# A change to a kernel

A Trainium2 kernel in Tile. Each change is traced through the code before it is run; then its result is given, and at the end why.

## The inputs

From the reference program:

~~~python
D_MODEL = 1024
BATCH = 1
SEQ = 256
DEPTH = 1
CHUNK = 64
N_MOD = 6
EPS = 1e-6
M_HEADS = 4
M_QK_DIM = 128
M_V_DIM = 256
M_QK_WIDTH = M_HEADS * M_QK_DIM
M_V_WIDTH = M_HEADS * M_V_DIM
CONV_WIDTH = 4
A_HEADS = 8
Q_LORA = 384
KV_LORA = 256
QK_NOPE = 128
QK_ROPE = 64
V_HEAD = 128
A_V_WIDTH = A_HEADS * V_HEAD
ROPE_THETA = 10000.0
Q_BLOCK = 128
N_BRANCHES = 2
IN_SIZES = (M_QK_WIDTH, M_QK_WIDTH, M_V_WIDTH, M_V_WIDTH, M_HEADS, M_HEADS,
            Q_LORA, KV_LORA, QK_ROPE, N_BRANCHES * D_MODEL)
D_IN = sum(IN_SIZES)
IN_SPLIT_POINTS = tuple(sum(IN_SIZES[:i + 1]) for i in range(len(IN_SIZES) - 1))
N_GROUPS = 4
EXPERTS_PER_GROUP = 8
N_EXPERTS = N_GROUPS * EXPERTS_PER_GROUP
TOP_K = 2
D_EXPERT = 256
MOE_BLOCK = 128
HEAD_DIM = 64
BLOCK_Q = 128
RMS_EPS = 1e-6
NEG_INF = -1e30
TINY = 1e-30
FOX_HEADS = 4
FORGET_BIAS_INIT = 3.0
DIL_WINDOWS = (128, 512, 2048)
DIL_RATES = (1, 4, 16)
DIL_HEADS_PER_GROUP = 2
NSA_HEADS = 6
NSA_KV_GROUPS = 2
NSA_SEL_TOPK = 8
def setup_inputs(seed=0):
    out = dict(first_inputs(seed))
    for name, value in second_inputs(seed + 1).items():
        if name != "x":
            out[name + "_2"] = value
    return out
def setup_inputs(seed=0):
    import zlib
    import numpy as np
    out = dict(_drawn_inputs(seed))
    spreads = {}
    factors = {'mod_b': 3.111,
     'norm1_g': 8.0,
     'conv_b': 8.0,
     'igate_b': 8.0,
     'fgate_b': 6.259,
     'q_norm_g': 8.0,
     'kv_norm_g': 8.0,
     'norm2_g': 5.02,
     'b_group': 8.0,
     'b_router': 8.0,
     'norm1_g_2': 6.038,
     'cmp_pe_2': 8.0,
     'norm2_g_2': 3.609,
     'conv_b_2': 5.184,
     'final_g_2': 2.786}
    for name, (base, spread) in spreads.items():
        noise = np.random.default_rng([zlib.crc32(name.encode()), seed]).standard_normal(out[name].shape)
        drawn = base * np.exp(spread * noise) if base else spread * noise
        out[name] = __import__('jax').numpy.asarray(drawn.astype(out[name].dtype))
    for name, factor in factors.items():
        out[name] = (out[name] * factor).astype(out[name].dtype)
    return out
~~~

## The kernel

This version passes the check below. Parts that the changes do not touch are left out, as marked.

~~~python
import numpy as np
from contextlib import ExitStack
import concourse.bass as bass
import concourse.tile as tile
from concourse import mybir
import concourse._compat as _compat
def _quiet(msg, *args, **kwargs):
    pass
_compat.warn_once_per_call_stack = _quiet
_compat.log.warn_once_per_call_stack = _quiet
F32 = mybir.dt.float32
F32R = mybir.dt.float32r
I32 = mybir.dt.int32
AF = mybir.ActivationFunctionType
OP = mybir.AluOpType
AX = mybir.AxisListType
PSUM = bass.MemoryType.PSUM
P = 128
T = 256
D = 1024
KD = D // P
EPS = 1e-6
BIG = -1e30
TINY = 1e-30
# ... lines 25 to 33 stand in the diff
PUMP0 = 2
PUMP1 = 1
PUMP = 1
LATE = 2
CAT = 4
SPLIT = 512
# ... lines 40 to 45 left out
def _cols(w, parts):
    return np.concatenate([w[:, a:b] for a, b in parts], axis=1)
def _tiles(w):
    K, N = w.shape
    return w.reshape(K // P, P, N // P, P).transpose(2, 1, 0, 3).reshape(N // P, P, K)
def _kblk(w, kb):
    K, N = w.shape
    return w.reshape(K // (P * kb), kb, P, N).transpose(0, 2, 1, 3).reshape(K // (P * kb), P, kb * N)
def _pad(w, n):
    return _kblk(np.concatenate([w, np.zeros((w.shape[0], n - w.shape[1]), w.dtype)], axis=1), KD)[0]
def _col(v):
    return v.reshape(-1, P).T
def _group(t, n):
    a, p, f = t.shape
    return t.reshape(a // n, n, p, f).transpose(0, 2, 1, 3).reshape(a // n, p, n * f)
COLS = {}
ROWS = {}
def _layout(parts, where):
    at = 0
# ... lines 65 to 68 left out
def tables():
# ... lines 70 to 101 left out
    for q, tt in enumerate((t0, t1)):
        out2.append((f"cval{q}", np.tile((ends <= tt).astype(f), (1, 6))))
    out2.append(("hsel", np.stack([(i // NCMP == h).astype(f) for h in range(6)], axis=1)))
    return tuple([(n, np.ascontiguousarray(a, dtype=f)) for n, a in o] for o in (first, out, tri, trig, out2))
def arrange(x, c, mod_w, mod_b, norm1_g, w_in, conv_w, conv_b, igate_b, fgate_b, q_norm_g, kv_norm_g,
# ... lines 107 to 112 left out
    at = dict(q=0, k=512, v=1024, o=2048, i=3072, f=3076, cq=3080, ckv=3464, kr=3720, g=3784)
    kr, kr1, kr2 = (at["kr"], at["kr"] + 64), (at["kr"], at["kr"] + 32), (at["kr"] + 32, at["kr"] + 64)
    p1 = _cols(w1, [(3080, 3464), (3464, 3720), kr, kr2, kr1, (0, 1024)])
    a = {}
    a["xT"] = x[0].reshape(T, KD, P).transpose(2, 1, 0).reshape(P, KD * T)
    half = np.concatenate([np.r_[512 * j:512 * j + 512, 1024 + 512 * j:1536 + 512 * j] for j in range(2)])
    a["mod0"] = mod_w[0][:, half].reshape(4, 2, P, 2, 1024).transpose(3, 0, 2, 1, 4).reshape(8, P, 2048)
    a["mod1"] = mod_w[0][:, 2048:4096].reshape(KD, P, 2048)
    a["mod2"] = mod_w[0][:, 4096:].reshape(4, 2, P, 2, 1024).transpose(3, 0, 2, 1, 4).reshape(8, P, 2048)
# ... lines 122 to 124 left out
    a["win_og"] = _group(_tiles(_cols(w1, [(2048, 3072), (3784, 5832)])), 2)
    uq = w_uq[0].reshape(384, 8, 192)
    rope = uq[:, :, 128:]
    a["uq"] = _group(_tiles(np.concatenate([
        uq[:, :, :128].reshape(384, 1024), rope.reshape(384, 512),
        np.concatenate([rope[:, :, 32:], rope[:, :, :32]], axis=2).reshape(384, 512)], axis=1)), 4)
    ukv = w_ukv[0].reshape(256, 8, 256)
    a["uk"] = _group(_tiles(ukv[:, :, :128].reshape(256, 1024)), 8)
    a["uv"] = _kblk(ukv[:, :, 128:].reshape(256, 1024), 2)
    bm, ba = _tiles(w_branch_m[0]), _tiles(w_branch_a[0])
# ... lines 135 to 142 stand in the diff
    acols = [(S["kc"], S["kc"] + 256), (S["qa"], S["qa"] + 512), (S["qb"], S["qb"] + 768)] + qc + [
        (S["ksl"], S["ksl"] + 128), (S["kwn"], S["kwn"] + 128), (S["g"], S["g"] + 3072)]
    tl = _tiles(_cols(w2, acols))
# ... lines 146 to 152 left out
    for n, w in (("ck1", cmp_k_w1_2), ("cv1", cmp_v_w1_2)):
        a[n] = w[0].reshape(2, 8, P, 256).transpose(0, 2, 1, 3).reshape(2, P, 2048)
    pc = w_pc_2[0].reshape(6, 64, D)
# ... lines 156 to 160 left out
    a["dn"] = _kblk(w_down_2[0], 2)
    sm = [("n2", _col(norm2_g[0])), ("cw", np.concatenate([_col(conv_w[0, j]) for j in range(4)], axis=1)),
          ("cb", _col(conv_b[0])), ("qg", _col(q_norm_g[0])), ("kvg", _col(kv_norm_g[0])),
          ("fg", _col(final_norm_g)), ("n12", _col(norm1_g_2[0])), ("n22", _col(norm2_g_2[0])), ("b2", _col(bcol2)),
          ("pe", cmp_pe_2[0].reshape(16, P).T),
# ... lines 166 to 186 left out
class Prog:
    def __init__(self, tc, I, O):
        self.tc, self.nc, self.I, self.O = tc, tc.nc, I, O
        self.where, self.rwhere = {}, {}
    def pool(self, es, name, bufs, side="left", space=None):
        kw = dict(name=name, bufs=bufs, reuse_waits="tile")
        if space is not None:
            kw["space"] = space
        else:
            kw["side"] = side
        return es.enter_context(self.tc.tile_pool(**kw))
# ... lines 198 to 200 left out
    def co(self, name, a=0, n=None):
        at, w = COLS[name]
        return self.where[name][:, at + a:at + a + (w - a if n is None else n)]
    def ro(self, name, a=0, n=None):
        at, w = ROWS[name]
        return self.rwhere[name][:, at + a:at + a + (w - a if n is None else n)]
# ... lines 207 to 212 left out
    def rows(self, pool, name, names, queue=None):
        n = self.I[name].shape[1]
        t = pool.tile([P, n], F32, name=name, tag=name)
# ... lines 216 to 235 stand in the diff
        hi = self.spl.tile([P, SPLIT], F32R, name="whi", tag="whi")[:, :F]
        lo = self.spl.tile([P, SPLIT], F32R, name="wlo", tag="wlo")[:, :F]
        nc.scalar.copy(hi, src)
        nc.vector.tensor_tensor(out=lo, in0=src, in1=hi.bitcast(F32), op=OP.subtract)
        return hi, lo
    def tile_a(self, src, act, outs):
        K = src.shape[-1] // P
        ah, al = act
        mm = self.nc.tensor.matmul
        where = {k: (out, k == k0, k == k1 - 1) for out, k0, k1 in outs for k in range(k0, k1)}
        for h0 in range(0, K, SPLIT // P):
            ks = range(h0, min(K, h0 + SPLIT // P))
            hi, lo = self.split(src[:, h0 * P:(ks[-1] + 1) * P])
            for k in ks:
                out, first, last = where[k]
                s = slice((k - h0) * P, (k - h0 + 1) * P)
                mm(out, hi[:, s], ah[:, k], start=first, stop=False)
                mm(out, hi[:, s], al[:, k], start=False, stop=False)
            for k in ks:
                out, first, last = where[k]
                s = slice((k - h0) * P, (k - h0 + 1) * P)
                mm(out, lo[:, s], ah[:, k], start=False, stop=last)
    def tile_b(self, src, N, act, k0, outs, first, last):
        mm = self.nc.tensor.matmul
        ah, al = act
        kb = src.shape[-1] // N
        step = max(1, SPLIT // N)
        for j in range(0, kb, step):
            n = min(step, kb - j)
            hi, lo = self.split(src[:, j * N:(j + n) * N])
# ... lines 266 to 283 left out
        for _ in range(3):
# ... lines 285 to 288 left out
    def sumsq1(self, ps, src, i, n, tmp, scale=1.0):
# ... lines 290 to 292 left out
        nc.scalar.activation(sq, src, AF.Square, scale=scale)
        j = 32 * (i % nt)
        nc.tensor.matmul(ps[j:j + 32, :T], self.co("ones", 0, 32), sq, start=i < nt, stop=i >= n - nt)
    def sumsq(self, ps, src, ks, tmp, scale=None):
# ... lines 297 to 299 left out
    def sumcol(self, ps, parts, col, tmp):
        nc = self.nc
        sb = []
        for part, nt, n in parts:
            sb.append(tmp.tile([P, T], F32, name="sqs", tag="x", bufs=5))
            nc.scalar.copy(sb[-1][:32 * nt], part[:32 * nt, :T])
        for i, (part, nt, n) in enumerate(parts):
# ... lines 307 to 309 left out
        for i, (part, nt, n) in enumerate(parts):
            s = slice(2 * i, 2 * i + 2)
            nc.vector.tensor_scalar(out=col[:, s], in0=ps[:, s], scalar1=float(n * EPS), scalar2=None, op0=OP.add)
    def few(self, src, w, width, n, psum, tmp):
        nc = self.nc
        nt = P // width
        part = psum("m", 1)
# ... lines 317 to 328 left out
            self.nc.tensor.matmul(ps[:, q * P:(q + 1) * P], col[:, q:q + 1].to_broadcast([P, P]), self.co("ident"),
                                  start=True, stop=True)
    def norm(self, out, src, ks, tmp, psum):
        part = psum("m", 1)
# ... lines 333 to 340 left out
        mm = self.nc.tensor.matmul
# ... lines 342 to 361 left out
    def turn(self, Pn, ps, out):
        nc = self.nc
        for j in range(3):
            s = slice(j * P, (j + 1) * P)
            nc.tensor.transpose(ps[:, s], Pn[:, s], self.co("ident"))
        nc.scalar.copy(out, ps[:, 0:384])
    def pv(self, out, v0, v1, PT, first=True, last=True):
        mm = self.nc.tensor.matmul
        mm(out[:, 0:256], v0, PT[:, 0:256], start=first, stop=False)
        mm(out[:, 128:256], v1, PT[:, 256:384], start=False, stop=last)
    def run(self, stop=None):
        tc, nc, I = self.tc, self.nc, self.I
        v, a, g, te = nc.vector, nc.scalar, nc.gpsimd, nc.tensor
        es = ExitStack()
        with es:
            keep = self.pool(es, "keep", 1)
            xT = keep.tile([P, KD, T], F32, name="xT")
            self.const(keep, "first", ["c", "modb", "n1"], nc.sync)
            nc.sync.dma_start(xT, I["xT"].rearrange("p (k t) -> p k t", k=KD))
# ... lines 381 to 389 stand in the diff
                self.dump("x1", xT)
# ... lines 391 to 397 stand in the diff
            self.block2()
    def mod(self, t0, W, src, psum, pool, load=None):
# ... lines 400 to 402 left out
        for ch in range(KD // kb):
            w = (load or self.load)(src(ch))
# ... lines 405 to 412 left out
    def modcols(self, ps, t0, W, psum, pool):
        nc = self.nc
        row = pool.tile([P, 512], F32, name="mrow", tag="yf", bufs=1)
        nc.scalar.copy(row[:, :W], ps[:, :W])
        nq = W // P
        tmp = psum("md", 1)
        for q in range(nq):
            nc.tensor.transpose(tmp[:, q * P:(q + 1) * P], row[:, q * P:(q + 1) * P], self.co("ident"))
# ... lines 421 to 424 left out
    def pump(self, n=1):
        while n and self.later:
            try:
                next(self.later[0])
                n -= 1
            except StopIteration:
                self.later.pop(0)
    def mixer(self, em):
        tc, nc, I = self.tc, self.nc, self.I
        v, a, g, te = nc.vector, nc.scalar, nc.gpsimd, nc.tensor
        mm = te.matmul
        xT, modc, cols = self.xT, self.modc, self.cols
        with ExitStack() as eo:
# ... lines 438 to 440 left out
            pb = self.pool(em2, "pb", 1, "right")
            ps = self.pool(eo, "ps1", 1, space=PSUM)
            def psum(tag, bufs):
                return ps.tile([P, 512], F32, name="ps_" + tag, tag=tag, bufs=bufs)
# ... lines 445 to 448 left out
            with ExitStack() as ei:
                pa = self.pool(ei, "pa", 1)
                tm = self.pool(ei, "tm", 2)
                hf, vaT, om, conv = [pa.tile([P, KD, T], F32, name=n) for n in ("hf", "va", "om", "conv")]
# ... lines 453 to 462 left out
                ac = cols[:, 0:8]
# ... lines 464 to 496 left out
                parts = [psum("s", 2) for _ in range(2)]
                groups = ((0, 3, "qg"), (3, 2, "kvg"))
                cn = act("cn")
                def win_a(ch):
# ... lines 501 to 512 left out
                    for j in range(2):
# ... lines 514 to 530 left out
                        else:
# ... lines 532 to 540 left out
                            th = tm.tile([P, T], F32, name="th", tag="x", bufs=5)
# ... lines 542 to 616 left out
                for hd in range(8):
# ... lines 618 to 624 left out
                    PT = tm.tile([P, 384], F32, name="PT", tag="PT")
# ... lines 626 to 653 left out
                cm = self.co("cmask").unsqueeze(1).to_broadcast([P, 2, P])
# ... lines 655 to 670 left out
                for ch in range(4):
                    w = self.load(I["win_og"][ch])
                    pp = psum("a", 2)
                    for j in range(2):
                        self.pump(PUMP)
                        self.tile_a(w[:, j * 1024:(j + 1) * 1024], h, [(pp[:, j * T:(j + 1) * T], 0, KD)])
                    a.activation(om[:, 2 * ch:2 * ch + 2], pp.rearrange("p (j t) -> p j t", j=2), AF.Tanh, scale=0.5)
                ym = act("ym")
                for hd in range(4):
                    self.pump(PUMP)
# ... lines 681 to 684 left out
                    for q, s in enumerate((slice(0, 128), slice(128, 384))):
# ... lines 686 to 690 left out
                    for q, s in enumerate((slice(0, 128), slice(128, 384))):
                        v.tensor_scalar(out=Pn[:, s], in0=Pn[:, s], scalar1=c[:, q:q + 1], scalar2=0.5, op0=OP.mult, op1=OP.mult)
                    PT = tm.tile([P, 384], F32, name="PT", tag="PT")
                    self.turn(Pn, psum("t", 1), PT)
                    yp = psum("y", 1)
                    for m in range(2):
                        hs = slice(hd * 256 + m * P, hd * 256 + (m + 1) * P)
                        self.pv(yp[:, m * T:(m + 1) * T], vm[:, 0, hs], vm[:, 1, hs], PT)
                    yf = tm.tile([P, 2, T], F32, name="yf", tag="yf", bufs=1)
# ... lines 700 to 715 stand in the diff
                w = self.load(I["br"][n])
                pp = psum("a", 2)
                self.tile_a(w[:, :1024], ym, [(pp[:, :T], 0, KD)])
                self.tile_a(w[:, 1024:], ya, [(pp[:, T:], 0, KD)])
                m1 = t2.tile([P, T], F32, name="m1", tag="m1")
                m2 = t2.tile([P, T], F32, name="m2", tag="m2")
                v.scalar_tensor_tensor(out=m1, in0=gates[:, n], scalar=1.0, in1=pp[:, :T], op0=OP.add, op1=OP.mult)
                v.scalar_tensor_tensor(out=m2, in0=gates[:, 8 + n], scalar=1.0, in1=pp[:, T:], op0=OP.add, op1=OP.mult)
                v.tensor_tensor(out=m1, in0=m1, in1=m2, op=OP.add)
                self.hilo(m1, mg[0][:, n], mg[1][:, n])
            g1 = cols[:, 16:24]
# ... lines 727 to 733 stand in the diff
            v.scalar_tensor_tensor(out=ac, in0=modc[:, 32:40], scalar=1.0, in1=self.co("n2"), op0=OP.add, op1=OP.mult)
            v.tensor_scalar(out=ac, in0=ac, scalar1=float(D ** 0.5), scalar2=None, op0=OP.mult)
            part, lpart = psum("m", 1), psum("md", 1)
            for ch in range(4):
                pp = psum("a", 2)
                for j in range(2):
                    n = 2 * ch + j
                    o = pp[:, j * T:(j + 1) * T]
                    self.tile_a(wo[ch][:, j * 1024:(j + 1) * 1024], mg, [(o, 0, KD)])
                    v.scalar_tensor_tensor(out=xT[:, n], in0=o, scalar=g1[:, n:n + 1], in1=xT[:, n], op0=OP.mult, op1=OP.add)
                    self.sumsq1(part, xT[:, n], n, KD, t2)
                    xa = t2.tile([P, T + 1], F32, name="xa", tag="xa")
                    v.tensor_scalar(out=xa[:, :T], in0=xT[:, n], scalar1=ac[:, n:n + 1], scalar2=None, op0=OP.mult)
# ... lines 747 to 752 stand in the diff
            v.tensor_copy(lsb, lpart[:, :T + 1])
            self.rsqrt(c[:, 2:4], c[:, 0:2], c[:, 4:6], c[:, 6:8])
            self.rs2 = c[:, 2:4]
# ... lines 756 to 766 left out
    def logsig(self, z, e):
        nc = self.nc
        nc.scalar.activation(e, z, AF.Abs)
        nc.scalar.activation(e, e, AF.Exp, scale=-1.0)
        nc.scalar.activation(e, e, AF.Ln, bias=1.0)
        nc.vector.scalar_tensor_tensor(out=z, in0=z, scalar=0.0, in1=e, op0=OP.min, op1=OP.subtract)
    def moe(self):
        tc, nc, I = self.tc, self.nc, self.I
        v, a, g, te = nc.vector, nc.scalar, nc.gpsimd, nc.tensor
        mm = te.matmul
        xT, modc, cols = self.xT, self.modc, self.cols
        with ExitStack() as eo:
            pm = self.pool(eo, "pm", 1, "right")
            tm = self.pool(eo, "tm2", 2, "right")
            ps = self.pool(eo, "ps2", 1, space=PSUM)
            def psum(tag, bufs):
                return ps.tile([P, 512], F32, name="ps_" + tag, tag=tag, bufs=bufs)
            ac, rsc, L = cols[:, 24:32], self.rs2, self.L
# ... lines 785 to 793 left out
            def col(name, w=NE):
                return pm.tile([P, 2, w], F32, name=name)
# ... lines 796 to 814 left out
            top(oh[:, 0], p1, NE, sc, 2)
            v.scalar_tensor_tensor(out=p2, in0=oh[:, 0], scalar=4.0 * BIG, in1=p1, op0=OP.mult, op1=OP.add)
            top(oh[:, 1], p2, NE, sc, 4)
# ... lines 818 to 822 left out
                mm(pp[:, 32:64], self.co("ones"), oh[:, i, 0], start=i == 0, stop=False)
                mm(pp[:, 32:64], self.co("ustrict"), oh[:, i, 1], start=False, stop=i == 1)
# ... lines 825 to 855 stand in the diff
                v.tensor_tensor(out=out, in0=out, in1=u, op=OP.mult)
            def weigh():
# ... lines 858 to 869 left out
                    v.tensor_scalar(out=W[:, q], in0=oh[:, 0, q], scalar1=wa[:, q, 0:1], scalar2=None, op0=OP.mult)
                    v.scalar_tensor_tensor(out=W[:, q], in0=oh[:, 1, q], scalar=wa[:, q, 1:2], in1=W[:, q], op0=OP.mult, op1=OP.add)
# ... lines 872 to 878 stand in the diff
                for q in range(2):
                    mm(pp[:, 0:NE], self.co("ones"), M[:, q], start=q == 0, stop=q == 1)
                v.tensor_copy(thr, pp[:, 0:NE])
                v.tensor_reduce(out=cm[:, 0:1], in_=thr, axis=AX.X, op=OP.max)
                v.scalar_tensor_tensor(out=eh, in0=thr, scalar=cm[:, 0:1], in1=self.co("riota", 0, NE), op0=OP.is_ge, op1=OP.mult)
                v.tensor_reduce(out=cm[:, 1:2], in_=eh, axis=AX.X, op=OP.max)
                v.tensor_scalar(out=eh, in0=eh, scalar1=cm[:, 1:2], scalar2=None, op0=OP.is_equal)
                v.tensor_scalar(out=cm[:, 1:2], in0=cm[:, 1:2], scalar1=-1.0, scalar2=float(NE), op0=OP.mult, op1=OP.add)
# ... lines 887 to 893 stand in the diff
                    v.tensor_reduce(out=ps2[:, :, i], in_=pr[:, i], axis=AX.X, op=OP.add)
            g2 = modc[:, 40:48]
            xgs = [pm.tile([P, 4, P], F32, name=f"xg{i}") for i in range(2)]
            Phs = {}
            def places(b):
                Phs[b] = []
                for q in range(2):
                    ph = tm.tile([P, P], F32, name=f"Ph{q}", tag=f"Ph{q}")
                    v.tensor_tensor(out=ph.rearrange("p (e c) -> p e c", e=4),
                                    in0=pos[:, q, 4 * b:4 * b + 4].unsqueeze(2).to_broadcast([P, 4, CAP]),
                                    in1=self.co("iota", 0, CAP).unsqueeze(1).to_broadcast([P, 4, CAP]), op=OP.is_equal)
                    Phs[b].append(ph)
            def gather(b):
                for hf in range(2):
                    o = psum("x", 2)
                    for i in range(4):
                        d = hf * 4 + i
                        for q in range(2):
                            mm(o[:, i * P:(i + 1) * P], hn[:, q, d * P:(d + 1) * P], Phs[b][q], start=q == 0, stop=q == 1)
                    for i in range(4):
                        d = hf * 4 + i
                        if hf:
                            v.tensor_scalar(out=xgs[hf][:, i], in0=o[:, i * P:(i + 1) * P], scalar1=ac[:, d:d + 1],
                                            scalar2=modc[:, 24 + d:25 + d], op0=OP.mult, op1=OP.add)
                        else:
                            a.activation(xgs[hf][:, i], o[:, i * P:(i + 1) * P], AF.Identity, scale=ac[:, d:d + 1],
# ... lines 920 to 933 stand in the diff
            def turned(b, ga):
                o = psum("x", 2)
                for k in range(2):
                    te.transpose(o[:, k * P:(k + 1) * P], ga[:, k * P:(k + 1) * P], self.co("ident"))
                aT = tm.tile([P, 2, P], F32, name="aT", tag="aT", bufs=1)
                a.copy(aT, o[:, 0:256].rearrange("p (k s) -> p k s", k=2))
                PT = tm.tile([P, T], F32, name="PT", tag="PT", bufs=1)
                o = psum("x", 2)
                for q in range(2):
                    ph = Phs[b][q]
                    v.tensor_tensor(out=ph.rearrange("p (e c) -> p e c", e=4), in0=ph.rearrange("p (e c) -> p e c", e=4),
                                    in1=W[:, q, 4 * b:4 * b + 4].unsqueeze(2).to_broadcast([P, 4, CAP]), op=OP.mult)
# ... lines 946 to 975 stand in the diff
                                    op0=OP.add, op1=OP.is_equal)
                o = psum("x", 2)
                for d in range(KD):
                    for q in range(2):
                        mm(o[:, d * CAP:(d + 1) * CAP], hn[:, q, d * P:(d + 1) * P], po[:, q], start=q == 0, stop=q == 1)
                xs = pm.tile([P, KD, CAP], F32, name="xs")
                for d in range(KD):
                    a.activation(xs[:, d], o[:, d * CAP:(d + 1) * CAP], AF.Identity, scale=ac[:, d:d + 1],
                                 bias=modc[:, 24 + d:25 + d])
                gu = psum("gu", 2)
                for d in range(KD):
                    mm(gu[:CAP], xs[:, d], w[d // 4][:, d % 4 * 512:(d % 4 + 1) * 512], start=d == 0, stop=d == KD - 1)
                ga = tm.tile([P, 256], F32, name="ga", tag="ga")[:CAP]
                act(ga, gu[:CAP, 0:256], gu[:CAP, 256:512])
                o = psum("x", 2)
                for k in range(2):
                    te.transpose(o[:, k * CAP:(k + 1) * CAP], ga[:, k * P:(k + 1) * P], self.co("ident")[:CAP, :CAP])
                aT = tm.tile([P, 2, P], F32, name="aT", tag="aT", bufs=1)[:, :, :CAP]
                a.copy(aT, o[:, 0:2 * CAP].rearrange("p (k s) -> p k s", k=2))
                PT = tm.tile([P, T], F32, name="PT", tag="PT", bufs=1)[:CAP]
                o = psum("x", 2)
                for q in range(2):
# ... lines 998 to 1009 stand in the diff
            spare()
            for b in range(NB):
                ga = gateup(b)
                if b + 1 < NB:
# ... lines 1014 to 1031 stand in the diff
        mm = te.matmul
        xT, g2 = self.xT, self.modc[:, 40:48]
        with tc.If(most > CAP, preferred_fallthrough_block=False):
# ... lines 1035 to 1076 stand in the diff
        mm = te.matmul
        xT, cols = self.xT, self.cols
        with ExitStack() as eo:
            self.spl = self.pool(eo, "spl2", SPL2, "right")
            pc = self.pool(eo, "pc", 1)
            self.pc = pc
            pact = self.pool(eo, "pact", 2, "right")
# ... lines 1084 to 1089 left out
            self.ffn(eo)
    def scaled(self, h, x, k, c):
        self.nc.scalar.activation(h[0][:, k], x[:, k], AF.Copy, scale=c[:, k:k + 1])
        self.nc.vector.scalar_tensor_tensor(out=h[1][:, k], in0=x[:, k], scalar=c[:, k:k + 1], in1=h[0][:, k].bitcast(F32),
                                            op0=OP.mult, op1=OP.subtract)
    def attend(self, ei):
        tc, nc, I = self.tc, self.nc, self.I
        v, a, g, te = nc.vector, nc.scalar, nc.gpsimd, nc.tensor
        mm = te.matmul
        xT, cols = self.xT, self.cols
        pa = self.pool(ei, "pa2", 1, "right")
        tm = self.pool(ei, "tm3", 2, "right")
        sm = self.pool(ei, "sm3", 4, "right")
        ps = self.pool(ei, "ps3", 1, space=PSUM)
        def psum(tag, bufs):
            return ps.tile([P, 512], F32, name="ps_" + tag, tag=tag, bufs=bufs)
# ... lines 1106 to 1113 left out
        parts = [psum("s", 2) for _ in range(2)]
# ... lines 1115 to 1183 left out
        for ch in range(1, EARLY):
            pps.append(prods(ch, h0))
        for ch, pp in enumerate(pps):
# ... lines 1187 to 1192 left out
        hf = pa.tile([P, 24, T], F32, name="hf2", tag="gt")
# ... lines 1194 to 1197 left out
        for ch in range(EARLY, 8):
# ... lines 1199 to 1213 left out
        gates = pa.tile([P, 24, T], F32, name="gates2", tag="gt")
# ... lines 1215 to 1228 left out
        for kv in range(2):
            F = tm.tile([P, 16, 2, NCMP], F32, name="F", tag="big6", bufs=1)
# ... lines 1231 to 1236 left out
            part = psum("a", 3)
# ... lines 1238 to 1278 left out
        cm = self.co("cmask").unsqueeze(1).to_broadcast([P, 2, P])
# ... lines 1280 to 1289 left out
        def finish(Pn, yo, vs):
            PT = tm.tile([P, 384], F32, name="PT", tag="PT")
# ... lines 1292 to 1306 left out
        for p in range(2):
            Pd = tm.tile([P, 3, 384], F32, name="Pd", tag="big6", bufs=1)
            for gi in range(3):
                S = psum("s", 2)
                self.scores(S, [(q_[:, 2 + gi], kz[:, 2 + gi, p])])
                at = COLS[f"dil{gi}0"][0]
# ... lines 1313 to 1332 left out
        for i in range(3):
            yp = psum("y", 2)
            for gi in range(2):
# ... lines 1336 to 1350 left out
                for b in range(2):
                    self.softmax(Pn[b], Pn[b], sm, gc[:, :, hd * 3 + 1 + b])
                    PT = tm.tile([P, 384], F32, name="PT", tag="PT")
# ... lines 1354 to 1384 left out
        for ch in range(11, 21 - LATE):
# ... lines 1386 to 1390 left out
        for ch in range(4):
# ... lines 1392 to 1396 left out
            m6 = tm.tile([P, 3, 2, T], F32, name="mm", tag="big6", bufs=1)
# ... lines 1398 to 1407 left out
        part = psum("s", 2)
        for ch in range(4):
# ... lines 1410 to 1419 left out
    def ffn(self, eo):
        tc, nc, I = self.tc, self.nc, self.I
        v, a, g, te = nc.vector, nc.scalar, nc.gpsimd, nc.tensor
        mm = te.matmul
        xT, cols = self.xT, self.cols
        pf = self.pool(eo, "pf", 1, "right")
        tm = self.pool(eo, "tm4", 2, "right")
        ps = self.pool(eo, "ps4", 1, space=PSUM)
        def psum(tag, bufs):
            return ps.tile([P, 512], F32, name="ps_" + tag, tag=tag, bufs=bufs)
# ... lines 1430 to 1441 left out
        def up(k, pp, r=None):
# ... lines 1443 to 1471 left out
        for k in range(KD):
            hf = tm.tile([P, T], F32, name="hf", tag="x", bufs=5)
# ... lines 1474 to 1476 left out
        def rows(q, j):
# ... lines 1478 to 1484 left out
        for k2 in range(KF // 2):
# ... lines 1486 to 1491 left out
            em = ExitStack()
# ... lines 1493 to 1495 left out
            for i, nh in steps:
                k = 2 * k2 + i
                ah, al = acts[k]
                hi, lo = self.split(w[:, i * 1024 + nh * 512:i * 1024 + nh * 512 + 512])
# ... lines 1500 to 1507 left out
        for nh in range(2):
# ... lines 1509 to 1517 left out
        for nh in range(2):
# ... lines 1519 to 1530 left out
    arrays, I = {}, {}
    for name, v in packed.items():
        arrays[f"in_{name}_dram"] = v
        I[name] = nc.dram_tensor(f"in_{name}_dram", v.shape, mybir.dt.from_np(v.dtype), kind="ExternalInput").ap()
# ... lines 1535 to 1539 left out
~~~

## The check

Each version is built for the chip and then run in the instruction-level simulator with its race detector on. The run must end, and the outputs must be finite and agree with the reference within bounds. A version can fail by a data race, a semaphore race, a deadlock, NaN or inf, wrong values, a read of memory that it has not written, or a refusal by the build. The simulator fills memory that was never written with NaN and refuses most reads of bytes that still belong to an earlier tile. Tile gives a tile its slot at its first write; tiles of one tag take their slots in the order in which the code first writes them, while other ready work may be reordered; a deadlock over slots is found when the kernel is built.

## Change 1, to the kernel above

~~~diff
--- before.py
+++ after.py
@@ -25,9 +25,9 @@
 NE = 32
 CAP = 32
 RING1 = 6
-RING2 = 6
-RING3 = 6
-RING4 = 5
+RING2 = 9
+RING3 = 5
+RING4 = 3
 EARLY = 5
 EARLY2 = 3
 SPL2 = 7
@@ -135,8 +135,8 @@
     a["br"] = np.concatenate([bm, ba], axis=2)
     a["wo"] = _group(_tiles(w_out[0]), 2)
     gu = np.concatenate([w_expert_gate[0], w_expert_up[0]], axis=2)
-    a["egu"] = gu.reshape(NE, 2, 4, P, 512).transpose(0, 1, 3, 2, 4).reshape(NE * 2, P, 2048)
-    a["edn"] = w_expert_down[0].reshape(NE, 2, P, D).transpose(0, 2, 1, 3).reshape(NE, P, 2048)
+    a["egu"] = gu.reshape(NE // 4, 4, KD, P, 512).transpose(0, 2, 3, 1, 4).reshape(NE // 4, KD, P, 2048)
+    a["edn"] = (w_expert_down[0].reshape(NE // 4, 4, 2, P, 2, 512).transpose(0, 4, 2, 3, 1, 5).reshape(NE // 4, 4, P, 2048))
     S = dict(qa=0, ka=256, va=512, fa=768, qb=772, kb=1156, vb=1540, qc=1924, kc=2308, vc=2436, ksl=2564,
              vsl=2692, kwn=2820, vwn=2948, gc=3076, g=3094)
     qc = [(S["qc"] + 64 * h, S["qc"] + 64 * h + 64) for h in (0, 3, 1, 4, 2, 5)]
@@ -216,20 +216,30 @@
         (queue or self.nc.scalar).dma_start(t, self.I[name].to_broadcast([P, n]))
         for k in names:
             self.rwhere[k] = t
-    def add_slots(self, es, name, n, after=0):
-        k = self.loads % len(self.slots) if self.slots else 0
-        old = self.slots[k:] + self.slots[:k]
-        self.slots = old[:after] + [self.pool(es, name, n)] * n + old[after:]
-        self.loads = 0
     def slot(self):
-        w = self.slots[self.loads % len(self.slots)].tile([P, 2048], F32, name="w", tag="w")
-        self.loads += 1
-        return w
+        return self.ring.tile([P, 2048], F32, name="w", tag="w")
     def load(self, src):
         w = self.slot()
         F = src.shape[-1]
         self.nc.sync.dma_start(w[:, :F], src)
         return w[:, :F]
+    def add_eslots(self, es, name, n):
+        self.eslots += [self.pool(es, name, n)] * n
+    def eslot(self):
+        w = self.eslots[self.eloads % len(self.eslots)].tile([P, 2048], F32, name="w", tag="w")
+        self.eloads += 1
+        return w
+    def issue(self, n=99):
+        while n and self.order and len(self.ahead) < len(self.eslots):
+            w = self.eslot()
+            for at, src in self.order.pop(0):
+                self.nc.sync.dma_start(at(w), src)
+            self.ahead.append(w)
+            n -= 1
+    def weights(self):
+        return self.ahead.pop(0)
+    def chunks(self, b):
+        return [[(lambda w: w, self.I[n][b, i])] for n, k in (("egu", KD), ("edn", 4)) for i in range(k)]
     def split(self, src):
         nc = self.nc
         F = src.shape[-1]
@@ -381,9 +391,9 @@
             self.const(keep, "tab0", ["ident", "ones", "sel32"], nc.sync)
             modc = keep.tile([P, 48], F32, name="modc")
             cols = keep.tile([P, 64], F32, name="cols")
-            self.slots, self.loads = [], 0
-            self.add_slots(es, "ring", RING1)
-            ring1 = self.slots
+            self.ring = self.pool(es, "ring", RING1)
+            self.eslots, self.eloads, self.ahead = [], 0, []
+            self.order = [x for b in range(NE // 4 - 1) for x in self.chunks(b)]
             self.xT, self.modc, self.cols, self.keep = xT, modc, cols, keep
             with ExitStack() as em:
                 self.mixer(em)
@@ -391,7 +401,6 @@
                 if stop == 1:
                     return
                 self.moe()
-            self.slots, self.loads = ring1, 0
             self.dump("x2", xT)
             if stop == 2:
                 return
@@ -700,16 +709,17 @@
                     v.scalar_tensor_tensor(out=yf, in0=om[:, 2 * hd:2 * hd + 2], scalar=1.0,
                                            in1=yp.rearrange("p (j t) -> p j t", j=2), op0=OP.add, op1=OP.mult)
                     self.hilo(yf, ym[0][:, 2 * hd:2 * hd + 2], ym[1][:, 2 * hd:2 * hd + 2])
-                gates = pb.tile([P, 16, T], F32, name="gates", tag="gt")
-                for ch in range(8):
-                    w = self.load(I["win_og"][4 + ch])
-                    pp = psum("a", 2)
-                    for j in range(2):
-                        self.pump(PUMP)
-                        self.tile_a(w[:, j * 1024:(j + 1) * 1024], h, [(pp[:, j * T:(j + 1) * T], 0, KD)])
-                    a.activation(gates[:, 2 * ch:2 * ch + 2], pp.rearrange("p (j t) -> p j t", j=2), AF.Tanh, scale=0.5)
                 self.pump(99)
-            self.add_slots(em, "ring2", RING2)
+            gates = pb.tile([P, 16, T], F32, name="gates", tag="gt")
+            self.add_eslots(em, "ring2", RING2)
+            for ch in range(8):
+                w = self.load(I["win_og"][4 + ch])
+                if ch == 3:
+                    self.issue(RING2)
+                pp = psum("a", 2)
+                for j in range(2):
+                    self.tile_a(w[:, j * 1024:(j + 1) * 1024], h, [(pp[:, j * T:(j + 1) * T], 0, KD)])
+                a.activation(gates[:, 2 * ch:2 * ch + 2], pp.rearrange("p (j t) -> p j t", j=2), AF.Tanh, scale=0.5)
             t2 = self.pool(em2, "t2", 2, "right")
             mg = act("mg", pb0, 1)
             for n in range(8):
@@ -727,7 +737,9 @@
             v.tensor_scalar(out=g1, in0=modc[:, 16:24], scalar1=0.5, scalar2=None, op0=OP.mult)
             em2.close()
             wo = [self.load(I["wo"][ch]) for ch in range(4)]
-            self.add_slots(em, "ring3", RING3)
+            self.add_eslots(em, "ring3", RING3)
+            self.eslots += [self.ring] * RING1
+            self.issue(RING3 + RING1 - 4)
             t2 = self.pool(eo, "t3", 2, "right")
             self.const(t2, "wr", ["wr"], nc.sync)
             ac = cols[:, 24:32]
@@ -747,6 +759,7 @@
                     g.tensor_copy(xa[:, T:], modc[:, 24 + n:25 + n])
                     r = 64 * (n % 2)
                     mm(lpart[r:r + 64, :T + 1], self.co("wr", n * 64, 64), xa, start=n < 2, stop=n >= KD - 2)
+                self.issue(1)
             c = self.keep.tile([P, 8], F32, name="c2")
             self.sumcol(psum("m", 1), [(part, 4, D)], c[:, 0:2], t2)
             lsb = t2.tile([P, T + 1], F32, name="lsb", tag="xa")
@@ -825,31 +838,9 @@
             v.scalar_tensor_tensor(out=pos, in0=pp[:, 0:64].rearrange("p (q e) -> p q e", q=2), scalar=1.0, in1=M,
                                    op0=OP.add, op1=OP.mult)
             self.dump("pos", pos)
-            self.add_slots(eo, "ring4", RING4, len(self.slots))
-            egu = I["egu"].rearrange("(e h) p f -> e h p f", h=2)
+            self.add_eslots(eo, "ring4", RING4)
+            self.issue()
             NB = NE // 4
-            def chunks(b):
-                return ([egu[e, hf] for hf in range(2) for e in range(4 * b, 4 * b + 4)] +
-                        [I["edn"][e] for e in range(4 * b, 4 * b + 4)])
-            order = []
-            for b in range(NB - 1):
-                order += chunks(b)
-            order[:4] = [[egu[e + i, 0][:, 1024 * r:1024 * r + 1024] for i in range(2)] for r in range(2) for e in (0, 2)]
-            ahead = []
-            def issue():
-                while order and len(ahead) < len(self.slots):
-                    src = order.pop(0)
-                    if isinstance(src, list):
-                        ahead.append(self.slot())
-                        for i in range(2):
-                            nc.sync.dma_start(ahead[-1][:, 1024 * i:1024 * i + 1024], src[i])
-                    else:
-                        ahead.append(self.load(src))
-            issue()
-            def weights(n):
-                w = ahead[:n]
-                del ahead[:n]
-                return w
             def act(out, gt, u):
                 a.activation(out, gt, AF.Tanh, scale=0.5)
                 v.scalar_tensor_tensor(out=out, in0=out, scalar=1.0, in1=gt, op0=OP.add, op1=OP.mult)
@@ -872,7 +863,7 @@
             thr = pm.tile([P, NE], F32, name="thr")
             eh = pm.tile([P, NE], F32, name="eh")
             cm = pm.tile([P, 4], F32, name="cm")
-            ci = pm.tile([P, 2], I32, name="ci")
+            ci = pm.tile([P, 3], I32, name="ci")
             ps2 = col("ps2", 2)
             def spare():
                 pp = psum("c", 2)
@@ -887,7 +878,9 @@
                 v.scalar_tensor_tensor(out=thr, in0=eh, scalar=float(-CAP), in1=thr, op0=OP.mult, op1=OP.add)
                 v.tensor_reduce(out=cm[:, 2:3], in_=thr, axis=AX.X, op=OP.max)
                 v.tensor_scalar(out=thr, in0=eh, scalar1=float(CAP), scalar2=float(CAP), op0=OP.mult, op1=OP.add)
-                v.tensor_copy(ci, cm[:, 1:3])
+                v.tensor_copy(ci[:, 0:2], cm[:, 1:3])
+                v.tensor_scalar(out=ci[:, 2:3], in0=ci[:, 0:1], scalar1=3, scalar2=None, op0=OP.bitwise_and)
+                v.tensor_scalar(out=ci[:, 0:1], in0=ci[:, 0:1], scalar1=2, scalar2=None, op0=OP.logical_shift_right)
                 for i, x in enumerate((pos, W)):
                     for q in range(2):
                         v.tensor_tensor(out=pr[:, i, q], in0=x[:, q], in1=eh, op=OP.mult)
@@ -920,14 +913,11 @@
                                          bias=modc[:, 24 + d:25 + d])
             def gateup(b):
                 gu = psum("gu", 2)
-                for hf in range(2):
-                    w = weights(4)
-                    for i in range(4):
-                        d = hf * 4 + i
-                        for j in range(4):
-                            wj, at = (w[i // 2 * 2 + j // 2], j % 2 * 2 + i % 2) if d < 4 and not b else (w[j], i)
-                            mm(gu[32 * j:32 * j + 32], xgs[hf][:, i, j * CAP:(j + 1) * CAP], wj[:, at * 512:(at + 1) * 512],
-                               start=d == 0, stop=d == KD - 1)
+                for d in range(KD):
+                    w = self.weights()
+                    for j in range(4):
+                        mm(gu[32 * j:32 * j + 32], xgs[d // 4][:, d % 4, j * CAP:(j + 1) * CAP], w[:, j * 512:(j + 1) * 512],
+                           start=d == 0, stop=d == KD - 1)
                 ga = tm.tile([P, 256], F32, name="ga", tag="ga")
                 act(ga, gu[:, 0:256], gu[:, 256:512])
                 return ga
@@ -946,30 +936,27 @@
                     te.transpose(o[:, q * P:(q + 1) * P], ph, self.co("ident"))
                 a.copy(PT, o[:, :T])
                 return aT, PT
-            def scatter(dn, PT, rows):
+            def scatter(dn, nh, PT, rows):
+                eo_ = tm.tile([P, 512], F32, name="eo", tag="eo")[:rows]
+                a.copy(eo_, dn[:rows])
+                for d0 in range(0, 4, 2):
+                    o = psum("c", 2)
+                    for i in range(2):
+                        d = nh * 4 + d0 + i
+                        mm(o[:, i * T:(i + 1) * T], eo_[:, (d0 + i) * P:(d0 + i + 1) * P], PT, start=True, stop=True)
+                        v.scalar_tensor_tensor(out=xT[:, d], in0=o[:, i * T:(i + 1) * T], scalar=g2[:, d:d + 1], in1=xT[:, d],
+                                               op0=OP.mult, op1=OP.add)
+            def down(aT, PT):
                 for nh in range(2):
-                    eo_ = tm.tile([P, 512], F32, name="eo", tag="eo")[:rows]
-                    a.copy(eo_, dn[nh][:rows])
-                    for d0 in range(0, 4, 2):
-                        o = psum("c", 2)
-                        for i in range(2):
-                            d = nh * 4 + d0 + i
-                            mm(o[:, i * T:(i + 1) * T], eo_[:, (d0 + i) * P:(d0 + i + 1) * P], PT, start=True, stop=True)
-                            v.scalar_tensor_tensor(out=xT[:, d], in0=o[:, i * T:(i + 1) * T], scalar=g2[:, d:d + 1], in1=xT[:, d],
-                                                   op0=OP.mult, op1=OP.add)
-            def down(b, aT, PT):
-                w = weights(4)
-                dn = [psum("dn", 2) for _ in range(2)]
-                for js in ((0, 1), (2,), (3,)) if b == NB - 1 else (range(4),):
-                    for nh in range(2):
-                        for k in range(2):
-                            for j in js:
-                                r = slice(j * CAP, (j + 1) * CAP)
-                                mm(dn[nh][r], aT[:, k, r], w[j][:, k * 1024 + nh * 512:k * 1024 + nh * 512 + 512],
-                                   start=k == 0, stop=k == 1)
-                scatter(dn, PT, P)
+                    dn = psum("dn", 2)
+                    for k in range(2):
+                        w = self.weights()
+                        for j in range(4):
+                            r = slice(j * CAP, (j + 1) * CAP)
+                            mm(dn[r], aT[:, k, r], w[:, j * 512:(j + 1) * 512], start=k == 0, stop=k == 1)
+                    scatter(dn, nh, PT, P)
             def extra():
-                w = weights(3)
+                w = [self.weights() for _ in range(3)]
                 po = pm.tile([P, 2, CAP], F32, name="po")
                 for q in range(2):
                     v.tensor_scalar(out=po[:, q], in0=self.co("iota", 0, CAP), scalar1=float(CAP), scalar2=ps2[:, q, 0:1],
@@ -998,12 +985,11 @@
                     v.tensor_scalar(out=po[:, q], in0=po[:, q], scalar1=ps2[:, q, 1:2], scalar2=None, op0=OP.mult)
                     te.transpose(o[:CAP, q * P:(q + 1) * P], po[:, q], self.co("ident"))
                 a.copy(PT, o[:CAP, :T])
-                dn = [psum("dn", 2) for _ in range(2)]
                 for nh in range(2):
+                    dn = psum("dn", 2)
                     for k in range(2):
-                        mm(dn[nh][:CAP], aT[:, k], w[2][:, k * 1024 + nh * 512:k * 1024 + nh * 512 + 512],
-                           start=k == 0, stop=k == 1)
-                scatter(dn, PT, CAP)
+                        mm(dn[:CAP], aT[:, k], w[2][:, (nh * 2 + k) * 512:(nh * 2 + k + 1) * 512], start=k == 0, stop=k == 1)
+                    scatter(dn, nh, PT, CAP)
             places(0)
             gather(0)
             weigh()
@@ -1014,18 +1000,24 @@
                     places(b + 1)
                     gather(b + 1)
                 aT, PT = turned(b, ga)
-                down(b, aT, PT)
-                issue()
+                down(aT, PT)
+                self.issue()
                 if b == NB - 3:
-                    e = nc.values_load(ci[0:1, 0:1], engines=(mybir.EngineType.SP,), min_val=0, max_val=NE - 1)
-                    order += [egu[bass.ds(e, 1), hf].rearrange("o p f -> (o p) f") for hf in range(2)]
-                    order += [I["edn"][bass.ds(e, 1)].rearrange("o p f -> (o p) f")]
-                    order += chunks(NB - 1)
-                    issue()
+                    eb, ej = [nc.values_load(ci[0:1, i:i + 1], engines=(mybir.EngineType.SP,), min_val=0, max_val=hi)
+                              for i, hi in ((0, NB - 1), (2, 3))]
+                    def four(w):
+                        return w.rearrange("p (i f) -> p i f", i=4)
+                    self.order += [[(four, self.expert(n, eb, ej, i0))] for n, i0 in (("egu", 0), ("egu", 4), ("edn", 0))]
+                    self.order += self.chunks(NB - 1)
+                    self.issue()
                 if b == NB - 2:
                     extra()
-                    issue()
+                    self.issue()
                     self.overflow(tm, pm, psum, hn, W, pos, thr, nc.values_load(ci[0:1, 1:2], min_val=0, max_val=T))
+    def expert(self, name, b, j, i0):
+        x = self.I[name].rearrange("b i p (j f) -> b j i p f", j=4)
+        j = slice(j, j + 1) if isinstance(j, int) else bass.ds(j, 1)
+        return x[bass.ds(b, 1), j, i0:i0 + 4].rearrange("o q i p f -> p (o q i) f")
     def overflow(self, tm, pm, psum, hn, W, pos, thr, most):
         tc, nc, I = self.tc, self.nc, self.I
         v, a, te = nc.vector, nc.scalar, nc.tensor
@@ -1035,42 +1027,47 @@
             Wo = pm.tile([P, 2, NE], F32, name="Wo")
             v.tensor_tensor(out=Wo, in0=pos, in1=thr.unsqueeze(1).to_broadcast([P, 2, NE]), op=OP.is_gt)
             v.tensor_tensor(out=Wo, in0=Wo, in1=W, op=OP.mult)
-            hT = self.slot().rearrange("p (k t) -> p k t", k=KD)
+            Wo = Wo.rearrange("p q (b j) -> p q j b", j=4)
+            hT = self.eslot().rearrange("p (k t) -> p k t", k=KD)
             for d in range(KD):
                 o = psum("x", 2)
                 for q in range(2):
                     te.transpose(o[:, q * P:(q + 1) * P], hn[:, q, d * P:(d + 1) * P], self.co("ident"))
                 a.activation(hT[:, d], o[:, :T], AF.Identity, scale=self.cols[:, 24 + d:25 + d], bias=self.modc[:, 24 + d:25 + d])
-            egu = I["egu"].rearrange("(e h) p f -> e h p f", h=2)
-            with tc.For_i(0, NE, 1) as e:
-                def part(src):
-                    return self.load(src.rearrange("o p f -> (o p) f"))
-                gu = [psum("gu", 2) for _ in range(2)]
-                for hf in range(2):
-                    w = part(egu[bass.ds(e, 1), hf])
+            with tc.For_i(0, NE // 4, 1) as b:
+                for j in range(4):
+                    def part(name, i0):
+                        w = self.eslot()
+                        nc.sync.dma_start(w.rearrange("p (i f) -> p i f", i=4), self.expert(name, b, j, i0))
+                        return w
+                    gu = [psum("gu", 2) for _ in range(2)]
+                    for hf in range(2):
+                        w = part("egu", 4 * hf)
+                        for q in range(2):
+                            for dd in range(4):
+                                d = 4 * hf + dd
+                                mm(gu[q], hT[:, d, q * P:(q + 1) * P], w[:, dd * 512:(dd + 1) * 512], start=d == 0, stop=d == KD - 1)
+                    aT = [tm.tile([P, 2, P], F32, name=n, tag=n, bufs=1) for n in ("aT", "PT")]
                     for q in range(2):
-                        for dd in range(4):
-                            d = 4 * hf + dd
-                            mm(gu[q], hT[:, d, q * P:(q + 1) * P], w[:, dd * 512:(dd + 1) * 512], start=d == 0, stop=d == KD - 1)
-                aT = [tm.tile([P, 2, P], F32, name=n, tag=n, bufs=1) for n in ("aT", "PT")]
-                for q in range(2):
-                    th = tm.tile([P, 512], F32, name="th", tag="eo")[:, 0:256]
-                    ac = tm.tile([P, 256], F32, name="ga", tag="ga")
-                    a.activation(th, gu[q][:, 0:256], AF.Tanh, scale=0.5)
-                    v.scalar_tensor_tensor(out=ac, in0=th, scalar=1.0, in1=gu[q][:, 0:256], op0=OP.add, op1=OP.mult)
-                    v.scalar_tensor_tensor(out=ac, in0=ac, scalar=Wo[:, q, bass.ds(e, 1)], in1=gu[q][:, 256:512], op0=OP.mult, op1=OP.mult)
-                    o = psum("x", 2)
-                    for k in range(2):
-                        te.transpose(o[:, k * P:(k + 1) * P], ac[:, k * P:(k + 1) * P], self.co("ident"))
-                    a.copy(aT[q], o[:, 0:256].rearrange("p (k s) -> p k s", k=2))
-                wd = part(I["edn"][bass.ds(e, 1)])
-                for q in range(2):
-                    for d in range(KD):
-                        o = psum("c", 2)
+                        th = tm.tile([P, 512], F32, name="th", tag="eo")[:, 0:256]
+                        ac = tm.tile([P, 256], F32, name="ga", tag="ga")
+                        a.activation(th, gu[q][:, 0:256], AF.Tanh, scale=0.5)
+                        v.scalar_tensor_tensor(out=ac, in0=th, scalar=1.0, in1=gu[q][:, 0:256], op0=OP.add, op1=OP.mult)
+                        v.scalar_tensor_tensor(out=ac, in0=ac, scalar=Wo[:, q, j, bass.ds(b, 1)], in1=gu[q][:, 256:512],
+                                               op0=OP.mult, op1=OP.mult)
+                        o = psum("x", 2)
                         for k in range(2):
-                            mm(o[:, :P], wd[:, k * D + d * P:k * D + (d + 1) * P], aT[q][:, k], start=k == 0, stop=k == 1)
-                        v.scalar_tensor_tensor(out=xT[:, d, q * P:(q + 1) * P], in0=o[:, :P], scalar=g2[:, d:d + 1],
-                                               in1=xT[:, d, q * P:(q + 1) * P], op0=OP.mult, op1=OP.add)
+                            te.transpose(o[:, k * P:(k + 1) * P], ac[:, k * P:(k + 1) * P], self.co("ident"))
+                        a.copy(aT[q], o[:, 0:256].rearrange("p (k s) -> p k s", k=2))
+                    wd = part("edn", 0)
+                    for q in range(2):
+                        for d in range(KD):
+                            o = psum("c", 2)
+                            for k in range(2):
+                                at = (d // 4 * 2 + k) * 512 + d % 4 * P
+                                mm(o[:, :P], wd[:, at:at + P], aT[q][:, k], start=k == 0, stop=k == 1)
+                            v.scalar_tensor_tensor(out=xT[:, d, q * P:(q + 1) * P], in0=o[:, :P], scalar=g2[:, d:d + 1],
+                                                   in1=xT[:, d, q * P:(q + 1) * P], op0=OP.mult, op1=OP.add)
     def block2(self):
         tc, nc, I = self.tc, self.nc, self.I
         v, a, g, te = nc.vector, nc.scalar, nc.gpsimd, nc.tensor
~~~

### Trace

1. The diff, in order.
 - Constants: RING2 6→9, RING3 6→5, RING4 5→3. These are SBUF slots of 2048 fp32, 8 KiB each.
 - `arrange`: new DRAM layouts for `egu` and `edn`.
 - `Prog`: `slot` draws from one pool `self.ring`. New `eslots`, `eloads`, `ahead`, `order`, `issue`, `weights`, `chunks`.
 - `run`: the ring and the order are made once, and the reset after `moe` goes.
 - `mixer`: `gates` moves out of `ei`, its `pump(PUMP)` calls go, `ring2` opens before it, and `issue(RING2)` runs at `ch == 3`. After `em2.close()` come ring3, six ring entries, `issue(7)` and four `issue(1)`.
 - `moe`: ring4, `issue()`, `ci` with 3 columns and two integer ops. `gateup`, `down`, `scatter`, `extra` and the dynamic loads are rewritten.
 - `overflow`: loop over 8 blocks with 4 static experts each, and `Wo` viewed as `p q j b`.

2. Layout of `egu`. `gu` is (32, 1024, 512), reshaped to (8, 4, 8, 128, 512) = (b, j, d, p, f). Transpose (0,2,3,1,4) gives (b, d, p, j, f), stored as (8, 8, 128, 2048). `gateup` reads tile d at `w[:, j * 512:(j + 1) * 512]`, which is expert 4b+j, rows d*128+p. It matches `xgs[d // 4][:, d % 4, ...]` for d = 0, 4 and 7.

3. Layout of `edn`. (32, 256, 1024) becomes (b, j, k, p, nh, f), and the transpose gives (b, nh, k, p, j, f), so the second index is nh*2+k. `down` pops for nh 0 then 1, k 0 then 1: entries 0, 1, 2, 3. The values agree.

4. Dynamic expert. `expert` views a block as b j i p f and takes one b, one j and four i, giving [128, 4, 512]. For `egu` the i index is d, so `w[d // 4][:, d % 4 * 512:...]` in `extra` reads correctly. For `edn` i is nh*2+k, and `extra` uses `(nh * 2 + k) * 512`. `overflow` uses `(d // 4 * 2 + k) * 512 + d % 4 * P`; d = 5, k = 1 gives 3*512+128, output column 640. Right. Do the size-1 axes merge with unequal strides? The removed lines merged `o p` after `egu[bass.ds(e, 1), hf]`, where the stride of o was 2*128*2048 against an extent of 128*2048, so a unit axis with a foreign stride is accepted.

5. Integer ops. `ci[:, 2:3]` takes `ci[:, 0:1] & 3` before the next line shifts `ci[:, 0:1]` right by 2. Expert 31 gives ej 3, eb 7, inside the limits `NB - 1` and 3. The Trainium skill's page on DVE scalar operands and raw-bit mode says AND and logical shifts are exact on the 32-bit lane with raw immediates. All operands are int32 in SBUF, and the immediates are Python integers.

6. Count of loads. `self.order` begins with 7*12 = 84.
 - `ch == 3`: nine loads, entries 0..8 (ring2).
 - After `wo`: seven, entries 9..13 (ring3) and 14, 15 (ring). `wo` holds 4 of ring's 6 slots, and the other two held `br` tiles whose readers are already written.
 - Each `issue(1)` takes one ring slot after the readers of `wo[ch]` are written: entries 16..19.
 - `moe`: length 23, `eloads` 20, so ring4 gets 20, 21, 22.
 Thus `ahead` is 23 and each block pops 12.

7. Tail of the order. After b = 5, 72 are popped and 12 remain. Three extras and 12 chunks are appended and 11 issued, the extras among them. After b = 6, 11 remain and 4 are issued, making 15. `extra` pops 3, then b = 7 pops its 12. No pop finds an empty list, and `order` is exhausted at load 98.

8. Could `overflow` lock on slots? It is traced with loads 87..98 live: entries 18..22 and 0..6. `hT` is call 99, entry 7. The loop body makes 12 calls, 100..111: entries 8..19. Ring2 holds seven live chunks, `hT` and call 100, which is nine of nine. Ring3 takes 101..105 in five free slots. Ring takes six calls, 106..111, while loads 87 and 88 stay live until `gateup(7)`, written after the If. Four ring slots are free. Calls 110 and 111 therefore need slots released by 106 and 107. Those tiles' readers are the expert's matmuls, all earlier in the same body. With slots taken from the pool of free ones, 110 waits on those matmuls alone and no cycle forms. A strict rotation would instead wait on load 87, read only after the If. The printed lines show a pool request, not a fixed slot number, so the suspicion closes with some risk left.

9. Moved gates. `pb` is on `em2`, still open, and the psum closure is on `eo`. `self.split` serves `br` after `ei` too. The allocation of `h` is left out; `act("ym")`, of the same form, is read after `ei`. `pump(99)` remains inside `ei`, so pending `mod` work ends before its pools close. Ring2's DMAs on SP may wait for tiles of `ei`; those readers precede them and need no later SP load.

10. PSUM. In `gateup` and `down` each j writes 32 rows from partition 32j, with `start` once per quadrant. The Trainium skill's PSUM page puts the clearing at bank × written quadrant, so d = 0 for j = 1 leaves j = 0's sum alone. `dn` takes one of two banks per nh, and `scatter` copies it out before the bank's tag comes round again.

11. Other users. `Wo[:, q, j, bass.ds(b, 1)]` addresses column 4b+j on a [P, 1] pointer scalar, the expert loaded. `aT` and `PT` with `bufs=1` are reused for each j after their `edn` readers. For block 2, `load` uses `self.ring`, which outlives `em`.

12. Space. In `moe` the slots number 6+9+5+3 = 23, as before (6+6+6+5). At ring3 the count is 20 against 18, and while gates run 15 against 12, but the four 8 KiB tiles of `pa` are gone by then. The full total cannot be formed.

13. Weighing. Layouts, indices, pops and quadrants agree. The riskiest new access is the twelve-tile loop body of `overflow` beside two live ring tiles, closed by the release of calls 106 and 107 after their own `mm(gu[q], ...)` lines. The mid-mixer space sum is second. The forecast is a pass, with a slot deadlock or a space refusal as the remaining doubt.

Verdict before the run: it passes the check (chance of passing: 73 in 100).

### Result

The version deadlocked.

~~~text
DeadlockException: Deadlock detected!
Tile w_5401 (needed by I-5134, BassTileConditionalBlock from kernel.py::1026) is waiting for a slot of tag 'w' (without tag= or offset=, a tile's tag is its name) of pool 'ring' (bufs=6); only 2 of that tag's slots are held (by w_4891, w_4893), but this control-flow block can't start until as many are free as its body uses.
If the tiles on a line above must be live at the same time, raise bufs= for their tag or give some of them another tag.
  line 1533, in kernel: with tile.TileContext(nc, schedule_with_timeline_sim=True) as tc:
~~~

## Trying a fix

The message says that a control-flow block needs more `w` slots of pool `ring` than are free: `bufs=6`, with 2 held by w_4891 and w_4893. By the count of loads, 87 and 88 hold ring entries 18 and 19 until `gateup(7)`, written after the If. `hT` is call 99, and the four-expert body of `overflow` makes calls 100 to 111; 106 to 111 are six tiles of `ring`, against four free slots. Step 8 saw the shortage but let tiles of the body share slots; the block asks for all six before starting. The change's `w = self.eslot()` inside `range(4)` sets this off. A pool without tiles held across the If can serve the body. Ring3 is one: its last loads, 78 to 82, belong to block 6, already consumed. Ring2 and ring4 hold chunks of block 7.

~~~diff
--- before.py
+++ after.py
@@ -1038,5 +1038,5 @@
                 for j in range(4):
                     def part(name, i0):
-                        w = self.eslot()
+                        w = self.eslots[RING2].tile([P, 2048], F32, name="w", tag="w")
                         nc.sync.dma_start(w.rearrange("p (i f) -> p i f", i=4), self.expert(name, b, j, i0))
                         return w
~~~

`self.eslots[RING2]` is the ring3 pool, so the body takes nothing from `ring`. Its twelve tiles share five slots, all free at the If, and each tile's readers precede the next expert's loads; `psum("c", 2)` already repeats beyond its two slots there. `hT` keeps one of ring2's two free slots. The risk is a fault hidden behind this deadlock, in the integer operations or block 2, or a block rule counting twelve slots. A pass is more likely. Chance of passing: 77 in 100.

The patched version passed the check.

The pass confirms that the body of `overflow` can start on ring3, and that its twelve `part` tiles can share five slots. It does not test the `bitwise_and` and shift lines alone, no printed line shows whether the run entered the If, and the patched version was not run on a chip. The patch cures the fault for the check and keeps the four-expert unrolling. The body's weights rotate over five slots instead of entries 8 to 19. A pool with tiles held across the If could serve part of the body too, if the body used no more of its slots than are free.

## Why change 1 failed

The rule comes from the message: a control-flow block starts only when each tag has as many free slots as the body uses for tiles that hold none yet. The passing run adds that more tiles than slots may be requested, if the pool is free. Before the change the block requested only `hT` and three loads beside twelve waiting chunks, out of 23 slots; that low demand protected these lines.

On a chip. The build stops while the instructions are being ordered, so no program exists and nothing reaches a chip.

On a chip. The build stops while the instructions are being ordered, so no program exists and nothing reaches a chip.

The trace in hindsight. Step 8 went wrong. It had the right numbers: loads 87 and 88 live in ring, four slots free, calls 106..111 asking for six. It then closed with "Calls 110 and 111 therefore need slots released by 106 and 107" and "no cycle forms". Slots can serve several tiles inside a block, as the patched version shows. What step 8 left out is the start of the block: it is scheduled as one discrete unit, and the slots that its body uses must be free first.

The printed code showed the rest: `with tc.If` encloses the loop, the Python loop over `j` makes twelve separate tiles where three stood before, and the readers of loads 87 and 88 come after. A total over all pools does not decide it. The contrast with "strict rotation" is beside the point. Step 13 repeated the false closure. Its second doubt, the mid-mixer space, is not borne out: the patched version passes with the same pools. Step 12's "while gates run 15 against 12" is a miscount beside the fault: before the change the `gates` loop ran ahead of the line that opened `ring2`, with the six slots of `ring` alone.

To carry over. When a change adds tile requests to a control-flow block, or holds more tiles across it, count for each pool and tag the slots that the whole body uses, at most `bufs`, add those held by other tiles, which the body does not use and whose readers come after the block, and compare with `bufs`. Reuse inside the body does not make up for slots that are held when the block starts.
